# A change to a kernel

A Trainium2 kernel in Tile. Each change is traced through the code before it is run; then its result is given, and at the end why.

## The inputs

From the reference program:

~~~python
D_MODEL = 2048
BATCH = 1
SEQ = 256
DEPTH = 2
HEAD_DIM = 128
MIX_WIDTH = 2048
Q_BLOCK = 128
ROPE_THETA = 10000.0
EPS = 1e-6
MASKED = -1e30
FORCED = 1e9
NSA_HEADS = 8
NSA_KV_GROUPS = 2
NSA_CMP_LEN = 32
NSA_CMP_STRIDE = 16
NSA_CMP_HIDDEN = 256
NSA_SEL_LEN = 64
NSA_SEL_TOPN = 16
NSA_WINDOW = 512
DIFF_HEADS = 4
DIFF_QK_DIM = 64
DIFF_V_DIM = 128
DSA_HEADS = 12
DSA_KV_HEADS = 4
IDX_HEADS = 16
IDX_DIM = 64
DSA_TOPK_MAX = 256
MEM_HEADS = 4
MEM_LEN = 256
EVEN_SPLITS = (
    NSA_HEADS * HEAD_DIM,
    6 * NSA_KV_GROUPS * HEAD_DIM,
    NSA_HEADS * 3,
    NSA_HEADS * HEAD_DIM,
    DIFF_HEADS * 2 * DIFF_QK_DIM,
    DIFF_HEADS * 2 * DIFF_QK_DIM,
    DIFF_HEADS * DIFF_V_DIM,
    DIFF_HEADS * DIFF_V_DIM,
    MEM_HEADS * HEAD_DIM,
    MEM_HEADS * HEAD_DIM,
)
EVEN_IN = sum(EVEN_SPLITS)
ODD_IN = sum(ODD_SPLITS)
DEPTH_2 = 1
POOL_WIDTH = 1024
POOL_WINDOWS = (2, 4, 8, 16)
POOL_GROUPS = len(POOL_WINDOWS)
POOL_GROUP = POOL_WIDTH // POOL_GROUPS
def setup_inputs(seed=0):
    out = dict(first_inputs(seed))
    for name, value in second_inputs(seed + 1).items():
        if name != "x":
            out[name + "_2"] = value
    return out
def setup_inputs(seed=0):
    import zlib
    import numpy as np
    out = dict(_drawn_inputs(seed))
    spreads = {}
    factors = {'norm_gain': 3.049,
     'mem_norm_gain': 8.0,
     'mem_qk_gain': 8.0,
     'nsa_qk_gain': 8.0,
     'diff_qk_gain': 5.539,
     'diff_lambda': 7.103,
     'diff_subln_gain': 6.381,
     'dsa_qk_gain': 8.0,
     'g_mix_2': 4.806,
     'g_cross_2': 8.0,
     'g_mem_2': 8.0,
     'g_ffn_2': 64.0,
     'g_final_2': 7.839}
    for name, (base, spread) in spreads.items():
        noise = np.random.default_rng([zlib.crc32(name.encode()), seed]).standard_normal(out[name].shape)
        drawn = base * np.exp(spread * noise) if base else spread * noise
        out[name] = __import__('jax').numpy.asarray(drawn.astype(out[name].dtype))
    for name, factor in factors.items():
        out[name] = (out[name] * factor).astype(out[name].dtype)
    return out
~~~

## The kernel

This version passes the check below. Parts that the changes do not touch are left out, as marked.

~~~python
from collections import deque
from contextlib import ExitStack
import numpy as np
import concourse.bass as bass
import concourse.tile as tile
from concourse import mybir
from concourse._compat import with_exitstack
F32 = mybir.dt.float32
F32R = mybir.dt.float32r
BF = mybir.dt.bfloat16
I32 = mybir.dt.int32
U32 = mybir.dt.uint32
# ... lines 13 to 18 left out
D = 2048
# ... lines 20 to 24 left out
def _const_layout():
# ... lines 26 to 28 left out
    off, o = {}, 0
    for n, w in items:
        off[n] = (o, w)
        o += w
    return off, o
C_OFF, C_TOT = _const_layout()
def _constants():
# ... lines 36 to 75 left out
    for g, w in enumerate(WINDOWS):
# ... lines 77 to 80 left out
class Piece:
    def __init__(self, gen):
        self.gen, self.wait, self.turn = gen, (), 0
# ... lines 84 to 86 left out
class Flow:
    WINDOW = 4
    def __init__(self):
        self.side = deque()
        self.turn = 0
        self.rate = 3
    def add(self, gen):
        p = Piece(gen)
        self.side.append(p)
        return p
    def pump(self, n=None):
        ready = []
        for p in self.side:
            if p.ready():
                ready.append(p)
                if len(ready) == self.WINDOW:
                    break
        ready.sort(key=lambda p: p.turn)
        for p in ready[:self.rate if n is None else n]:
            self.turn += 1
            p.turn = self.turn
# ... lines 108 to 113 left out
    def need(self, *pieces):
        while not all(p.done for p in pieces):
            assert self.pump(), "side work waits for work that is not there"
        return pieces[0].value if len(pieces) == 1 else [p.value for p in pieces]
@with_exitstack
def stack_kernel(ctx: ExitStack, tc: tile.TileContext, io):
# ... lines 120 to 123 left out
    hp = ctx.enter_context(tc.tile_pool(name="hp", bufs=8))
    W = {"pool": ctx.enter_context(tc.tile_pool(name="wp", bufs=1)), "raw": 4, "hi": 2, "lo": 2}
    lay = ctx.enter_context(ExitStack())
    lc = lay.enter_context(tc.tile_pool(name="lc", bufs=1))
    gp = lc.tile([128, 7, KT], F32, name="gp")
    nc.sync.dma_start(gp, io["gains_p"])
    ident = cp.tile([128, 128], F32, name="ident")
    cst = lc.tile([128, C_OFF["dmul"][0] - 128], F32, name="cst")
# ... lines 132 to 134 left out
    identb = lc.tile([128, 128], BF, name="identb")
    causb = lc.tile([128, 128], BF, name="causb")
    ones = lc.tile([128, 1], F32, name="ones")
# ... lines 138 to 140 left out
    mg = lc.tile([128, 4], F32, name="mg")
    mgain = lc.tile([128, 2], F32, name="mgain")
    def load_consts():
        nc.sync.dma_start(ident, io["consts"][:, :128])
        nc.sync.dma_start(mg, io["mem_gain_p"])
        nc.sync.dma_start(cst, io["consts"][:, 128:C_OFF["dmul"][0]])
# ... lines 147 to 153 left out
    def raw_block(src, pool=None):
        n = src.shape[1]
        if pool is None:
            raw = W["pool"].tile([128, 1024], F32, name="wr", bufs=W["raw"])[:, :n]
        else:
            raw = pool.tile([128, 1024], F32, name="hT")
        nc.sync.dma_start(raw, src)
        return raw
    def split_block(src, lo_eng=None, pool=None, into=None):
        n = src.shape[1]
        raw = raw_block(src, pool)
        hi = into[0] if into else W["pool"].tile([128, 1024], F32R, name="wh", bufs=W["hi"])[:, :n]
        nc.scalar.activation(hi, raw, AF.Copy)
        lo = into[1] if into else W["pool"].tile([128, 1024], F32R, name="wl", bufs=W["lo"])[:, :n]
        (lo_eng or nc.vector).tensor_tensor(lo, raw, hi.bitcast(F32), op=OP.subtract)
        return hi, lo
    ring = [0]
    def new_pair(pool=None):
        if pool is None:
            ring[0] += 1
            pool = hp if (ring[0] - 1) % 13 < 8 else W["yp"]
        return pool.tile([128, 2, 2, 256], F32R, name="hT")
# ... lines 176 to 180 left out
    def split_T(t, src, gain):
        if gain is None:
# ... lines 183 to 188 left out
    def row_scale(A, tot, bank):
        A.rstd = sp.tile([128, 2], F32, name="rstd", bufs=3)
        power_rstd(A.rstd, tot, 1.0 / D)
        pt = bank()
        for tb in range(2):
            nc.tensor.transpose(pt[:, tb * 128:(tb + 1) * 128],
                                A.rstd[:, tb:tb + 1].to_broadcast([128, 128]), ident)
        A.bc = sp.tile([128, 256], F32, name="rbc", bufs=2)
        nc.vector.tensor_copy(A.bc, pt[:, :256])
    class Acts:
        def __init__(self, gsel, pair=new_pair):
# ... lines 200 to 203 left out
        def new(self):
            if len(self.T) % 2 == 0:
                self.two = self.pair()
            self.T.append(self.two[:, len(self.T) % 2])
# ... lines 208 to 221 left out
        for tb in range(2):
# ... lines 223 to 228 left out
    def proj_N(blks, T, psum, order=None):
        P = [psum.tile([128, 512], F32, name="pp") for _ in range(2)]
        order = order or range(len(blks))
        for i, b in enumerate(order):
            hi, lo = split_block(blks[b])
            for part in range(2):
                for j in range(2):
                    h = T[2 * b + j]
                    w = slice(j * 512, (j + 1) * 512)
                    for tb in range(2):
                        t = slice(tb * 128, (tb + 1) * 128)
                        if part == 0:
                            mm(P[tb], h[:, 0, t], hi[:, w], i == 0 and j == 0, False)
                            mm(P[tb], h[:, 1, t], hi[:, w], False, False)
                        else:
                            mm(P[tb], h[:, 0, t], lo[:, w], False, i == len(blks) - 1 and j == 1)
            fl.pump()
        return P
    def proj_T(blks, T, psum, bc, dst):
        out = []
        for u in range(2):
            P = [psum.tile([128, 512], F32, name="pp") for _ in range(2)]
            for b in range(4):
                hi, lo = split_block(blks[4 * u + b])
                for part in range(2):
                    for j in range(4):
                        k = 4 * b + j
                        for c in range(2):
                            w = slice(j * 256 + c * 128, j * 256 + (c + 1) * 128)
                            if part == 0:
                                mm(P[c], hi[:, w], T[k].rearrange("p s t -> p (s t)"), k == 0, False)
                            else:
                                mm(P[c][:, :256], lo[:, w], T[k][:, 0, :], False, k == KT - 1)
# ... lines 262 to 266 left out
            nc.gpsimd.tensor_tensor(o, o, bc[:, None, :].to_broadcast([128, 2, 256]), op=OP.mult)
            out.append(o)
        return out
    def proj_small(src, n, hT, bank):
        hi, lo = [], []
# ... lines 272 to 274 left out
        while k < KT:
            m = min(per, KT - k)
            hi, lo = split_block(src[:, k * n:(k + m) * n])
            for j in range(m):
                w = slice(j * n, (j + 1) * n)
                mm(P, hi[:, w], hT[k][:, 0, :], k == 0, False)
                mm(P, hi[:, w], hT[k][:, 1, :], False, False)
                mm(P, lo[:, w], hT[k][:, 0, :], False, k == KT - 1)
                k += 1
        return P
    def blocks(name, c):
        a = io[name]
        return [a[c, b] for b in range(a.shape[1])]
    def warm_up(bank):
        wa = lc.tile([128, 512], BF, name="wa")
        nc.vector.memset(wa, 0.0)
        wb = lc.tile([128, 1], F32, name="wb")
        nc.scalar.activation(wb, ones, AF.Copy)
        ps = bank()
        for _ in range(12):
            mm(ps, wa[:, :128], wa, True, True)
    with lay:
        W["yp"] = lay.enter_context(tc.tile_pool(name="yp", bufs=5))
# ... lines 298 to 300 left out
        def bank(n=None):
            t = sd.tile([128, 512], F32, name="sd")
            return t if n is None else t.rearrange("p (a b) -> p a b", a=n)
# ... lines 304 to 312 left out
        def evac_N(P, rstd, name="raw"):
            out = []
            for tb in range(2):
                r = t2(name)
                nc.scalar.activation(r, P[tb], AF.Copy, scale=rstd[:, tb:tb + 1])
                out.append(r)
            return out
        def head_rms(raw, nh, dim):
            ss = lc.tile([128, 8], F32, name="hss", bufs=4)
# ... lines 322 to 324 left out
            r = lc.tile([128, 8], F32, name="hr", bufs=4)
            power_rstd(r[:, :nh], ss[:, :nh], 1.0 / dim)
            return r
        def rope(out, raw, cg, sg, nh, dim):
# ... lines 329 to 332 left out
            nc.gpsimd.tensor_tensor(t1, raw, cg[:, None, :].to_broadcast([p, nh, dim]), op=OP.mult)
            nc.vector.tensor_tensor(ta[:, :, :half], raw[:, :, half:],
                                    sg[:, None, :half].to_broadcast([p, nh, half]), op=OP.mult)
            nc.vector.tensor_tensor(ta[:, :, half:], raw[:, :, :half],
                                    sg[:, None, half:].to_broadcast([p, nh, half]), op=OP.mult)
            nc.gpsimd.tensor_tensor(out, t1, ta, op=OP.add)
        def gain_tables(cg, sg, cos, sin, gain, nt, dim):
            p = cos.shape[0]
            half = dim // 2
            g = gain[:p, None, :].to_broadcast([p, nt, dim])
# ... lines 343 to 345 left out
        def transpose4(dst, src, nt, scale=None):
# ... lines 347 to 349 left out
            if scale is None:
# ... lines 351 to 353 left out
        def softmax_rows(S, n, W, sc, mult=None):
            m = lc.tile([128, 2], F32, name="smm", bufs=4)
            nc.vector.tensor_reduce(m[:, :n], S[:, :n, :W], axis=AX.X, op=OP.max)
            nb = lc.tile([128, 2], F32, name="smb", bufs=4)
# ... lines 358 to 362 left out
            l = lc.tile([128, 2], F32, name="sml", bufs=4)
            for j in range(n):
                s = sc if isinstance(sc, float) else sc[:, j:j + 1]
                if mult is None:
# ... lines 367 to 372 left out
            rl = lc.tile([128, 2], F32, name="smr", bufs=4)
# ... lines 374 to 385 left out
        def g_attn_head(qs, ks, sc, masks, causal, mult=None):
            pT = t4("pT").rearrange("p (j s t) -> p j s t", j=2, s=2)
            for tb in range(2):
                W = 128 * (tb + 1) if causal else 256
                t = slice(tb * 128, (tb + 1) * 128)
                S = bank(2)
                for j in range(2):
                    mk = masks(tb) if masks else []
                    mm(S[:, j, :W], qs[j][:, t], ks[j][:, :W], j == 0, j == 1 and not mk)
                    for i, (off, m) in enumerate(mk):
                        mm(S[:, j, off:W], identb, m, False, j == 1 and i == len(mk) - 1)
# ... lines 397 to 413 left out
        def z_in(blks, A):
            out = []
            for z in proj_T(blks, A.T, pp, A.bc, lambda u: t2p("zr")):
# ... lines 417 to 419 left out
                out.append(th)
            return out
        class Mixed:
            def __init__(self, *order):
                self.order = order
                self.T, self.piece = [None] * KT, [None] * KT
            def put(self, k, src, gain=None):
                if k % 2 == 0:
                    self.two = new_pair()
                self.T[k] = self.two[:, k % 2]
# ... lines 430 to 444 left out
        def out_proj(name, Y, src, dst, nxt):
            for c in range(4):
                row = []
                for tb in range(2):
                    t = t2("xc")
                    nc.sync.dma_start(t, src[:, tb, c * 512:(c + 1) * 512])
                    row.append(t)
                P = proj_N(blocks(name, c), Y, pp, Y.order)
# ... lines 453 to 456 left out
        def g_prep(raw, dst, nh, dim, cg=None, sg=None, q_scale=None, rows_scale=False, scale=None, nt=4, rot=None):
            for tb in range(2):
# ... lines 459 to 465 left out
                if cg is not None or rows_scale:
                    src = t2("qro")
                    o3 = src[:, :nh * dim].rearrange("p (h d) -> p h d", h=nh)
                    if cg is not None:
                        rope(o3, r3, cg[:, tb, :], sg[:, tb, :], nh, dim)
                        r3 = o3
                    if rows_scale:
                        nc.gpsimd.tensor_tensor(o3, r3, r[:, :nh, None].to_broadcast([128, nh, dim]), op=OP.mult)
# ... lines 474 to 479 left out
        def mem_kv(layer, A, src=None):
# ... lines 481 to 485 left out
            pk = fl.add(g_prep(raw, kT, 4, 128, rows_scale=True, scale=mgain[:, layer:layer + 1]))
# ... lines 487 to 490 left out
            return kT, v, pk
        def mem_q(blks, A, mem):
            raw = evac_N(proj_N(blks, A.T, pp), A.rstd)
            qT = heads4("mqT")
            qs = lc.tile([128, 2, 4], F32, name="mqs", bufs=2)
# ... lines 496 to 498 left out
            kT, v, pk = mem
            def pair(hh):
                hs = (2 * hh, 2 * hh + 1)
                yield [pq, pk]
# ... lines 503 to 507 left out
        class FromT:
# ... lines 509 to 512 left out
            def load(self):
                if self.n < 8:
# ... lines 515 to 517 left out
                    self.xs.append(t)
                    self.n += 1
            def __getitem__(self, k):
                while len(self.A.T) <= k:
# ... lines 522 to 528 left out
                    if self.acc is None:
# ... lines 530 to 545 left out
        def layer0(la, xdst, nxt):
            M, X = Acts(MG), Acts(NG)
            mem0 = mem_kv(0, M, FromT(M, io["memT"], load_consts))
            xt = FromT(X, io["xT"])
            pe = la.tile([128, 2, 32], F32, name="pe")
            nc.sync.dma_start(pe, io["cmp_pe"])
            w2 = la.tile([128, 2, 2, 128], F32, name="w2")
            nc.sync.dma_start(w2, io["cmp_w2"])
            rows = t2("rows")
            nc.sync.dma_start(rows, io["rows"][:, :512].to_broadcast([128, 512]))
            rows2 = t2("rows")
            nc.sync.dma_start(rows2, io["rows"][:, 512:1024].to_broadcast([128, 512]))
# ... lines 558 to 581 left out
            lm = lc.tile([128, 4], F32, name="lm", bufs=1)
# ... lines 583 to 594 left out
            for kv, rawT in enumerate(proj_T(W_(2), X.T, pp, X.bc, lambda u: t2p("rawT"))):
# ... lines 596 to 598 left out
                for u in range(2):
                    for g in range(2):
                        nc.vector.tensor_tensor(
                            b[:, 16 * u:16 * u + 16, g, :15], r4[:, :, g, u:u + 15],
                            pe[:, kv, 16 * u:16 * u + 16, None].to_broadcast([128, 16, 15]), op=OP.add)
                blk.append(b)
            kcT = la.tile([128, 2, 15], F32, name="kcT")
            vc = la.tile([15, 2, 128], F32, name="vc")
            def compress(kv):
                ph = bank()[:, :256]
                for i in range(8):
                    w = raw_block(io["cmp_w1"][kv, i])
# ... lines 611 to 613 left out
                    for _ in range(3):
# ... lines 615 to 638 left out
                ss = lc.tile([128, 8], F32, name="hss", bufs=4)
# ... lines 640 to 642 left out
                r = lc.tile([128, 8], F32, name="hr", bufs=4)
# ... lines 644 to 646 left out
                nc.gpsimd.tensor_tensor(ko, ko, r[:15, :2, None].to_broadcast([15, 2, 128]), op=OP.mult)
# ... lines 648 to 654 left out
            def kv_sw(c, nm):
                P = proj_N(W_(c), X.T, pp)
                kT[nm], vv[nm] = t2p("kT" + nm), t2p("v" + nm)
                raw = [t2("raw") for _ in range(2)]
# ... lines 659 to 681 left out
            def g_diff(tb):
                yield dP
                W = 128 * (tb + 1)
                t = slice(tb * 128, (tb + 1) * 128)
                o = t2("don").rearrange("p (h d) -> p h d", h=4)
                for hp2 in range(2):
                    ps, rls = [], []
                    for j in range(2):
# ... lines 690 to 696 left out
                        ps.append(p)
                        rls.append(rl)
# ... lines 699 to 722 left out
                nc.vector.tensor_tensor(o, o, r[:, :4, None].to_broadcast([128, 4, 128]), op=OP.mult)
                nc.gpsimd.tensor_tensor(o, o, subg[:, None, :].to_broadcast([128, 4, 128]), op=OP.mult)
# ... lines 725 to 727 left out
            def g_gates(Pg):
# ... lines 729 to 731 left out
                for tb in range(2):
                    pt = bank(4)
                    nc.tensor.transpose(pt[:, 0, :24], gT[:, tb * 128:(tb + 1) * 128], ident[:24, :24])
                    zg = lc.tile([128, 24], F32, name="zg", bufs=2)
# ... lines 736 to 738 left out
            def g_cprob(wait):
                yield wait
                cm = con("cmpmask").rearrange("p (t c) -> p t c", t=2)
                for tb in range(2):
# ... lines 743 to 748 left out
                    nc.vector.tensor_tensor(s, pc3, cm[:, tb, None, :].to_broadcast([128, 8, 15]), op=OP.add)
                    m = lc.tile([128, 8], F32, name="cm", bufs=2)
                    nc.vector.tensor_reduce(m, s, axis=AX.X, op=OP.max)
                    nc.vector.tensor_scalar(m, m, -1e20, None, op0=OP.max)
                    nc.vector.tensor_tensor(s, s, m[:, :, None].to_broadcast([128, 8, 15]), op=OP.subtract)
                    nc.vector.tensor_tensor(s, s, qsc[:, tb, :, None].to_broadcast([128, 8, 15]), op=OP.mult)
# ... lines 755 to 760 left out
                    nc.vector.tensor_tensor(s, s, m[:, :, None].to_broadcast([128, 8, 15]), op=OP.mult)
                    yield
            def g_nsa_head(h, wait):
# ... lines 764 to 766 left out
                for tb in range(2):
                    W = 128 * (tb + 1)
                    t = slice(tb * 128, (tb + 1) * 128)
                    S = bank(2)
                    for j, nm in enumerate(("s", "w")):
# ... lines 772 to 774 left out
                    sc = lc.tile([128, 2], F32, name="nsc", bufs=4)
                    nc.vector.tensor_copy(sc, qsc[:, tb, h:h + 1].to_broadcast([128, 2]))
# ... lines 777 to 783 left out
            def g_nsa_out(h0, pc, heads):
# ... lines 785 to 793 left out
                for hj in range(2):
# ... lines 795 to 797 left out
                    for j, nm in enumerate(("s", "w")):
# ... lines 799 to 805 left out
            def g_zb(zb, on):
                ys = []
                for tb in range(2):
# ... lines 809 to 814 left out
                    ys.append(th)
# ... lines 816 to 835 left out
            gP = fl.add(g_gates(proj_small(io["w_ag"], 24, X.T, bank)))
            nsa_q(1)
            pc = fl.add(g_cprob(cP + qP + [gP]))
            nos = []
            for h0 in range(0, 8, 2):
                hd = [fl.add(g_nsa_head(h, [kP["s"], kP["w"], gP, qP[h // 4]])) for h in (h0, h0 + 1)]
                nos.append(fl.add(g_nsa_out(h0, pc, hd)))
# ... lines 843 to 851 left out
            out_proj("w_out0", Y, io["x"], xdst, nxt)
            return mem1
        def layer1(la, X, mem1, xsrc, xdst, nxt):
            rstd, rbc = X.rstd, X.bc
            rows = t2("rows")
            nc.sync.dma_start(rows[:, :256], io["rows"][:, R_DSA:R_DSA + 256].to_broadcast([128, 256]))
# ... lines 858 to 862 left out
            for o in (0, 128):
# ... lines 864 to 866 left out
                tabs.append((cg, sg))
# ... lines 868 to 870 left out
            def index_q(c):
                raw = evac_N(proj_N(W_(c), X.T, pp), rstd)
                iqT.append(heads4("iqT"))
                iP.append(fl.add(g_prep(raw, iqT[c], 8, 64, c64, s64)))
# ... lines 875 to 897 left out
            iP.append(fl.add(g_index_k(proj_small(io["w_ik"], 80, X.T, bank))))
            index_q(1)
            selb = la.tile([128, 2, 256], BF, name="selb")
            def g_index(tb):
                yield iP
                t = slice(tb * 128, (tb + 1) * 128)
                W = 128 * (tb + 1)
                acc = la.tile([128, 256], F32, name="acc", bufs=2)
                for hh in range(8):
                    Ss = []
                    for j in range(2):
# ... lines 909 to 911 left out
                        Ss.append(S)
# ... lines 913 to 923 left out
                m8 = lc.tile([128, 8], F32, name="m8", bufs=2)
# ... lines 925 to 966 left out
        def mixer(ap2, X, xsrc, xdst, X2, nxt):
            rstd = X.rstd
            posi = lc.tile([128, 2], I32, name="posi", bufs=1)
            nc.sync.dma_start(posi, io["pos"])
            posf = lc.tile([128, 2], F32, name="posf", bufs=1)
            nc.vector.tensor_copy(posf, posi)
            ang = lc.tile([128, 2, 16], F32, name="ang", bufs=1)
# ... lines 974 to 976 left out
            for f, shift in ((0, 0.25), (1, 0.0)):
                kk = lc.tile([128, 2, 16], F32, name="angk", bufs=2)
                rr = lc.tile([128, 2, 16], F32, name="angr", bufs=2)
# ... lines 980 to 991 left out
            nc.sync.dma_start(dmul, io["consts"][:, o:o + 512].rearrange("p (t s) -> p t s", t=2))
# ... lines 993 to 995 left out
            nc.sync.dma_start(psc, io["pool_scale"])
            Y = Mixed(4, 5, 6, 7, 0, 1, 2, 3)
            def part_rope(raw, tb):
# ... lines 999 to 1001 left out
                cb = cs[:, tb, 0, None, :].to_broadcast([128, 4, 16])
                sb = cs[:, tb, 1, None, :].to_broadcast([128, 4, 16])
                for u in range(2):
                    nc.vector.tensor_tensor(a[:, :, 16 * u:16 * u + 16], r3[:, :, 16 * u:16 * u + 16], cb, op=OP.mult)
# ... lines 1006 to 1036 left out
            def pool_in(c):
                pv = evac_N(proj_N(W_(c), X.T, pp), rstd, "dv")
                return pv, raw_block(io["w_pool"][c])
            def g_pool(g, pv, wpl):
                bm = t2p("bm")
                o = C_OFF["pool"][0] + g * 512
                nc.sync.dma_start(bm, io["consts"][:, o:o + 512].rearrange("p (s t) -> p s t", s=2))
# ... lines 1044 to 1076 left out
            FromT(M2, io["mem2T"]).scale()
# ... lines 1078 to 1099 left out
        xd0, xd1 = io["xd0"], io["xd1"]
        X1, XM, XC, XP = Acts(NGM0), Acts(GMIX), Acts(GCROSS), Acts(GFFN, lambda: new_pair(hp))
        with tc.tile_pool(name="ap0", bufs=1) as ap0:
            mem1 = layer0(ap0, xd0, X1)
        with tc.tile_pool(name="ap1", bufs=1) as ap1:
            layer1(ap1, X1, mem1, xd0, xd1, XM)
        with tc.tile_pool(name="ap2", bufs=1) as ap2:
            mixer(ap2, XM, xd1, xd0, XC, XP)
        hT, rbc = XP.T, XP.bc
    peer(nc, tc, io, xd1, hT, rbc, hp, sp, W, ident, mm, split_block, proj_T, blocks, power_rstd, new_pair)
ND = 4
NC = 128 - ND
FIRST = (0, 76)
SECOND = (26, 103)
def peer(nc, tc, io, xd, hT, rbc, hp, sp, W, ident, mm, split_block, proj_T, blocks, power_rstd, new_pair):
    cd = io["cd"]
    with ExitStack() as es:
        pk = es.enter_context(tc.tile_pool(name="pk", bufs=1, reuse_waits="tile"))
# ... lines 1118 to 1128 left out
        nc.sync.dma_start(iota, io["consts"][:, o:o + 128])
        sk = carve(256).rearrange("p (a k) -> p a k", a=2)
        nc.sync.dma_start(sk, io["sub_keys"])
        eT = pk.tile([128, 2, 256], F32, name="eT")
        gP = pk.tile([128, 3, 256], F32, name="gP")
        iob = pk.tile([128, 128], BF, name="iob")
        ust = pk.tile([128, 128], BF, name="ust")
        oneb = pk.tile([128, 1], BF, name="oneb")
        row = pk.tile([128, 1], F32, name="row")
        posi = pk.tile([128, NC], I32, name="posi")
        more = pk.tile([1, 4], F32, name="more")
        flag = pk.tile([1, 1], I32, name="flag")
# ... lines 1141 to 1145 left out
        with ExitStack() as pu_stack:
# ... lines 1147 to 1150 left out
            for c in range(4):
                for q in proj_T(blocks("w_pq", c), hT, pu, rbc,
                                lambda u: carve(512).rearrange("p (j t) -> p j t", j=2)):
                    qT += [q[:, 0, :], q[:, 1, :]]
            stiles = [carve(512).rearrange("p (h k) -> p h k", h=4) for _ in range(4)]
            s2 = [carve(128) for _ in range(2)]
            cands = [carve(256) for _ in range(4)]
            v12 = [[carve(128).rearrange("p (h k) -> p h k", h=8) for _ in range(2)] for _ in range(2)]
            i12 = [[carve(128).rearrange("p (h k) -> p h k", h=8) for _ in range(2)] for _ in range(2)]
            f12 = [[carve(128).rearrange("p (h k) -> p h k", h=8) for _ in range(2)] for _ in range(2)]
            scv = [carve(128).rearrange("p (h k) -> p h k", h=8) for _ in range(2)]
            sci = [carve(128).rearrange("p (h k) -> p h k", h=8) for _ in range(2)]
            c12 = [[carve(128).rearrange("p (h k) -> p h k", h=8) for _ in range(2)] for _ in range(2)]
            e12 = [[carve(128).rearrange("p (h k) -> p h k", h=8) for _ in range(3)] for _ in range(2)]
            oh = [carve(1024).rearrange("p (h k i) -> p h k i", h=4, k=16) for _ in range(2)]
            gt = [carve(16) for _ in range(2)]
            gb = [carve(128).bitcast(BF).rearrange("p (a k) -> p a k", a=2) for _ in range(2)]
            gr = [carve(128) for _ in range(2)]
# ... lines 1169 to 1177 left out
            def topk_steps():
                n = 0
                for tb in range(2):
                    t = slice(tb * 128, (tb + 1) * 128)
                    for hg in range(2):
                        st = []
                        for a in range(2):
# ... lines 1185 to 1189 left out
                            st.append(s)
                        n += 1
                        for h in range(4):
# ... lines 1193 to 1196 left out
                            nc.gpsimd.tensor_tensor(
                                cd_.rearrange("p (i j) -> p i j", i=16),
                                v12[tb][0][:, hh, :, None].to_broadcast([128, 16, 16]),
                                v12[tb][1][:, hh, None, :].to_broadcast([128, 16, 16]), op=OP.add)
# ... lines 1201 to 1208 left out
                    io16 = iota[:, None, None, :16].to_broadcast([128, 4, 16, 16])
                    for a in range(2):
                        for hg in range(2):
                            hs = slice(4 * hg, 4 * hg + 4)
                            w = oh[hg]
                            nc.vector.tensor_tensor(w, c12[tb][a][:, hs, :, None].to_broadcast([128, 4, 16, 16]), io16,
                                                    op=OP.is_equal)
                            nc.gpsimd.tensor_tensor(w, w, f12[tb][a][:, hs, None, :].to_broadcast([128, 4, 16, 16]),
# ... lines 1217 to 1220 left out
                    nc.vector.tensor_tensor(gate, scv[tb], scv[tb][:, :, 0:1].to_broadcast([128, 8, 16]), op=OP.subtract)
# ... lines 1222 to 1225 left out
                    nc.vector.tensor_tensor(gate, gate, den[:, 8:, None].to_broadcast([128, 8, 16]), op=OP.mult)
# ... lines 1227 to 1229 left out
                    nc.vector.tensor_copy(eT[:, :, t], pt[:, :2, :])
                    g0, r = gb[tb], gr[tb]
                    nc.vector.tensor_copy(g0[:, 0, :], pt[:, 2, :])
                    nc.vector.tensor_copy(gP[:, 0, t], g0[:, 0, :])
                    nc.vector.tensor_tensor(r, pt[:, 2, :], gP[:, 0, t], op=OP.subtract)
                    yield
                    nc.vector.tensor_copy(g0[:, 1, :], r)
                    nc.vector.tensor_copy(gP[:, 1, t], g0[:, 1, :])
                    nc.vector.tensor_tensor(gP[:, 2, t], r, gP[:, 1, t], op=OP.subtract)
                    yield
            def u_block(e2, nt, pool_lo, pool_end=True):
                end = nc.gpsimd if pool_end else nc.vector
                P = pu.tile([128, 512], F32, name="pp")
                for b in range(2):
                    hi, lo = split_block(io["w_u"][e2, b], nc.gpsimd if pool_lo and b else None)
                    for j in range(8):
                        k = 8 * b + j
                        mm(P, hi[:, j * 128:(j + 1) * 128], hT[k].rearrange("p s t -> p (s t)"), k == 0, False)
                    for j in range(8):
                        k = 8 * b + j
                        mm(P[:, :256], lo[:, j * 128:(j + 1) * 128], hT[k][:, 0, :], False, k == KT - 1)
                a = pk.tile([128, 256], F32, name="ua", bufs=2)
# ... lines 1252 to 1263 left out
            while not done:
                u_block(n0, 0, True)
                n0 += 1
                for _ in range(per):
# ... lines 1268 to 1274 left out
            def g_quad(q4, n):
                ps = pq.tile([128, 4, 128], F32, name="pq")
                for u in range(4):
                    t = 4 * q4 + u
                    w = pk.tile([128, 4, 128], BF, name="oh", bufs=3)
                    nc.vector.tensor_scalar(w[:, 0, :], iob, eT[:, 0, t:t + 1], None, op0=OP.is_equal)
                    for a in range(3):
                        nc.vector.tensor_scalar(w[:, 1 + a, :], iob, eT[:, 1, t:t + 1], gP[:, a, t:t + 1],
                                                op0=OP.is_equal, op1=OP.mult)
                    for a in range(3):
                        mm(ps[:, u, :], w[:, 0, :], w[:, 1 + a, :], u == 0 and a == 0, u == 3 and a == 2)
                    mm(cnt[:, t // 128, :], w[:, 0, :], w[:, 1, :], t == 0, t == 255)
                t4 = slice(4 * q4, 4 * q4 + 4)
                v = ps.rearrange("p t e -> p e t")
                nc.vector.tensor_tensor(C[:, :n, t4], C[:, :n, t4], v[:, :n], op=OP.mult)
                if n < 128:
                    nc.scalar.activation(C[:, n:, t4], v[:, n:], AF.Copy)
            def places():
                tmp = W["pool"].tile([128, 1024], F32, name="wr", bufs=W["raw"])
                M = tmp[:, :256].bitcast(BF).rearrange("p (c e) -> p c e", c=4)
                T = tmp[:, 256:512].bitcast(BF).rearrange("p (c e) -> p c e", c=4)
                X = tmp[:, 512:1024].rearrange("p (c e) -> p c e", c=4)
                e = slice(0, NC)
                nc.vector.tensor_scalar(X[:, :2, e], cnt[:, :, e], 0.0, None, op0=OP.is_gt)
                nc.vector.tensor_tensor(M[:, 1, e], X[:, 0, e], X[:, 1, e], op=OP.mult)
                nc.vector.tensor_tensor(M[:, 0, e], X[:, 0, e], M[:, 1, e], op=OP.subtract)
                nc.vector.tensor_tensor(M[:, 2, e], X[:, 1, e], M[:, 1, e], op=OP.subtract)
                nc.vector.tensor_tensor(X[:, 2, e], X[:, 0, e], M[:, 2, e], op=OP.add)
                nc.vector.tensor_scalar(M[:, 3, e], X[:, 2, e], -1.0, 1.0, op0=OP.mult, op1=OP.add)
                pt = pq.tile([128, 4, 128], F32, name="pq")
                for c in range(4):
                    mm(pt[:NC, 0, c:c + 1], M[:, c, e], oneb, c == 0, c == 3)
                nc.vector.tensor_copy(T[:NC], pt[:NC, 0, :4, None].to_broadcast([NC, 4, 128]))
                ps = pq.tile([128, 4, 128], F32, name="pq")
                for c in range(4):
                    mm(ps[:, c, e], ust, M[:, c, e], c == 0, False)
                    for d in range(c):
                        mm(ps[:, c, e], T[:NC, d, :], oneb[:NC].to_broadcast([NC, NC]), False, False)
                    mm(ps[:, c, e], T[:NC, c, :], ust[:NC, e], False, c == 3)
                nc.vector.tensor_tensor(X[:, :, e], M[:, :, e], ps[:, :, e], op=OP.mult)
                at = tmp[:, 256:256 + NC]
                nc.vector.tensor_reduce(at, X[:, :, e].rearrange("p c e -> p e c"), axis=AX.X, op=OP.add)
                nc.vector.tensor_copy(posi, at)
                nc.vector.tensor_scalar(more[:, 0:1], ps[:1, 1, 0:1], -1.0, 128.0 * SECOND[0], op0=OP.mult, op1=OP.add)
                nc.vector.tensor_scalar(more[:, 1:2], ps[:1, 2, 0:1], -128.0 * FIRST[1], None, op0=OP.add)
                nc.vector.tensor_scalar(more[:, 2:3], ps[:1, 3, 0:1], -128.0 * SECOND[1], None, op0=OP.add)
                nc.vector.tensor_reduce(more[:, 3:4], more[:, 0:3], axis=AX.X, op=OP.max)
                nc.vector.tensor_scalar(flag, more[:, 3:4], 0.0, None, op0=OP.is_gt)
            sent = [0]
            def send(e2):
                i = nc.gpsimd.indirect_dma_start(cd, bass.IndirectOffsetOnAxis(posi[:, e2:e2 + 1], 0), C[:, e2, :],
                                                 None).ins
                tc.declare_no_dep(i, group="rows", reason="every row has a place of its own")
                tc.add_to_no_dep_group("rows", i)
                sent[0] += 1
            q4, q_end = 0, 98
            for e2 in range(n0, 128):
                u_block(e2, 4 * q4, False, q4 < 64)
                while q4 < 64 and q4 * (q_end - n0) < 64 * (e2 + 1 - n0):
                    g_quad(q4, e2 + 1)
                    q4 += 1
                    if q4 == 64:
                        places()
                if q4 == 64:
                    for _ in range(6):
                        if sent[0] < min(e2, NC):
                            send(sent[0])
            while sent[0] < NC:
                send(sent[0])
            assert q4 == 64
        py_pool = es.enter_context(tc.tile_pool(name="py", bufs=1, space=PSUM, reuse_waits="tile"))
        py = [[None] * 4 for _ in range(2)]
        for d in (2, 3, 0, 1):
            for tb in range(2):
                py[tb][d] = py_pool.tile([128, 512], F32, name=f"py{tb}{d}")
        def halves(dst, src):
            nc.scalar.activation(dst[:, 0, :], src, AF.Copy)
            nc.vector.tensor_tensor(dst[:, 1, :], src, dst[:, 0, :].bitcast(F32), op=OP.subtract)
        def product(c2, b, hi, lo, tbs, first=False, off=0):
            for tb in tbs:
                t = slice(tb * 128 - off, (tb + 1) * 128 - off)
                for j in range(2):
                    o = py[tb][2 * b + j]
                    w = slice(j * 512, (j + 1) * 512)
                    mm(o, c2[:, 0, t], hi[:, w], first, False)
                    mm(o, c2[:, 1, t], hi[:, w], False, False)
            for tb in tbs:
# ... lines 1362 to 1383 stand in the diff
                product(c2, b, hi, lo, (0, 1), first=i == 0)
# ... lines 1385 to 1396 stand in the diff
                off = 128 * tbs[0]
                halves(c2[:, :, :128], c[:, off:off + 128])
            return c2, v, off
        def packed(j, tbs):
            c2, v, off = fetch(j, tbs)
            for b in range(2):
                hi, lo = split_half(v, b)
                product(c2, b, hi, lo, tbs, off=off)
        def halves_of(j):
            return tuple(tb for tb, (a, z) in enumerate((FIRST, SECOND)) if a <= j < z)
# ... lines 1407 to 1441 stand in the diff
                    hi, lo = ws[c // 2]
                    w = slice(c % 2 * 512, (c % 2 + 1) * 512)
                    mm(py[tb][c], c2[:, 0, t], hi[:, w], False, False)
                    mm(py[tb][c], c2[:, 1, t], hi[:, w], False, False)
                    mm(py[tb][c], c2[:, 0, t], lo[:, w], False, i == 1)
                nc.vector.tensor_tensor(y[:, c, :], y[:, c, :], py[tb][c], op=OP.add)
                junk = sp.tile([128, 512], BF, name="junk", bufs=1)
                nc.scalar.activation(junk, y[:, c, :], AF.Square, accum_out=ss[:, c:c + 1])
            for c in (0, 2):
                nc.vector.tensor_tensor(y[:, c, :], y[:, c, :], g[:, c, :], op=OP.mult)
            tot = sp.tile([128, 2], F32, name="xtot", bufs=2)[:, :1]
            nc.vector.tensor_reduce(tot, ss, axis=AX.X, op=OP.add)
# ... lines 1454 to 1465 stand in the diff
        m, e = np.frexp(rest)
        c = float(np.ldexp(np.floor(np.ldexp(m, 9)), int(e) - 9))
        out.append(c)
        rest -= c
    out.append(float(np.float32(rest)))
    return out
def _blocks(w, cols, turned=()):
    w = np.asarray(w)
    def chunk(c, n):
        return w[:, c:c + n].reshape(-1, 1024 // n, 128, n).transpose(0, 2, 1, 3).reshape(-1, 128, 1024)
    return np.stack([np.concatenate([chunk(c, 256), chunk(c + 256, 256)]) if i in turned else chunk(c, 512)
                     for i, c in enumerate(cols)])
def _prep(inp):
    a = {}
    def rows(v):
        return np.ascontiguousarray(v.reshape(2, 128, D).transpose(1, 0, 2))
    def pk(v):
        return v.reshape(KT, 128).T
    def colsT(v):
        return v.T.reshape(4, 4, 128, 256).transpose(0, 2, 1, 3).reshape(4, 128, 1024)
    a["x"] = rows(inp["x"][0])
    a["xT"] = colsT(inp["x"][0])
    a["memT"] = colsT(inp["mem"][0])
    a["mem2T"] = colsT(inp["mem_2"][0])
    a["consts"] = _constants()
    a["gains_p"] = np.stack([pk(inp["norm_gain"][0]), pk(inp["norm_gain"][1]), pk(inp["mem_norm_gain"]),
                             pk(inp["g_mix_2"][0]), pk(inp["g_cross_2"][0]), pk(inp["g_mem_2"][0]),
                             pk(inp["g_ffn_2"][0])], 1)
    a["mem_gain_p"] = np.ascontiguousarray(inp["mem_qk_gain"].reshape(4, 128).T)
    a["rows"] = np.concatenate([inp["nsa_qk_gain"][0].ravel(), inp["diff_qk_gain"][0].ravel(),
                                inp["diff_subln_gain"][0].ravel(), inp["diff_lambda"][0].ravel(),
                                inp["dsa_qk_gain"][0].ravel()])[None]
    wm = inp["mem_w_kv"]
    a["w_mem"] = np.concatenate([_blocks(wm[0], (0, 512)), _blocks(wm[1], (0, 512))])
    a["w_cross"] = np.concatenate([_blocks(inp["w_ck_2"][0], (0,), (0,)), _blocks(inp["w_cv_2"][0], (0,)),
                                   _blocks(inp["w_cq_2"][0], (0,), (0,))])
    we = inp["even_w_in"][0]
    a["w_even"] = _blocks(we, (1536, 2048, 1024, 0, 512, 5656, 3608, 4120, 4632, 2584, 3096, 5144, 6168), (2, 9, 10, 12))
    a["w_ag"] = np.ascontiguousarray(we[:, 2560:2584].reshape(KT, 128, 24).transpose(1, 0, 2)).reshape(128, KT * 24)
    a["w_out0"] = _blocks(inp["w_out"][0], (0, 512, 1024, 1536))
    a["cmp_w1"] = np.ascontiguousarray(
        inp["nsa_cmp_w1"][0].reshape(2, 8, 4, 128, 256).transpose(0, 1, 3, 2, 4)).reshape(2, 8, 128, 1024)
    a["cmp_w2"] = np.ascontiguousarray(inp["nsa_cmp_w2"][0].reshape(2, 2, 128, 128).transpose(2, 0, 1, 3))
    a["cmp_pe"] = np.ascontiguousarray(inp["nsa_cmp_pos"][0].transpose(2, 0, 1))
    wo = inp["odd_w_in"][0]
    a["w_odd"] = _blocks(wo, (2560, 3072, 1536, 2048, 0, 512, 1024, 3664, 4176, 4688, 5200, 5712), (7, 8, 9, 11))
    a["w_ik"] = np.ascontiguousarray(wo[:, 3584:3664].reshape(KT, 128, 80).transpose(1, 0, 2)).reshape(128, KT * 80)
    a["w_out1"] = _blocks(inp["w_out"][1], (0, 512, 1024, 1536))
    a["w_in2"] = _blocks(inp["w_in_2"][0], range(0, 4096, 512))
    a["w_pool"] = np.ascontiguousarray(
        inp["w_pool_2"][0].reshape(2, 2, 2, 128, 256).transpose(0, 3, 1, 2, 4)).reshape(2, 128, 1024)
    a["pool_scale"] = np.ascontiguousarray(inp["pool_scale_2"][0].reshape(8, 128).T)
    a["pos"] = np.ascontiguousarray(inp["positions_2"][0].reshape(2, 128).T)
    a["w_out2"] = _blocks(inp["w_out_2"][0], (0, 512, 1024, 1536))
    a["w_co"] = _blocks(inp["w_co_2"][0], (0, 512, 1024, 1536))
    a["w_pq"] = _blocks(inp["w_pq_2"][0], (0, 512, 1024, 1536), range(4))
    a["sub_keys"] = np.ascontiguousarray(np.stack([inp["sub_keys_1_2"][0].T, inp["sub_keys_2_2"][0].T], 1))
    a["w_u"] = np.ascontiguousarray(
        inp["w_u_2"][0].reshape(128, 128, 2, 8, 128).transpose(1, 2, 4, 3, 0)).reshape(128, 2, 128, 1024)
    a["w_v"] = inp["w_v_2"][0].reshape(128, 128, D).transpose(1, 0, 2).reshape(128 * 128, D)
    a["g_final"] = inp["g_final_2"][None]
    return {k: np.ascontiguousarray(v) for k, v in a.items()}
def build(arrays):
    import concourse.bacc as bacc
    nc = bacc.Bacc("TRN2", target_bir_lowering=False, num_devices=1)
    io = {k: nc.dram_tensor(k, v.shape, mybir.dt.from_np(v.dtype), kind="ExternalInput").ap()
          for k, v in arrays.items()}
    for nm in ("xd0", "xd1"):
        io[nm] = nc.dram_tensor(nm, (128, 2, D), F32, kind="Internal").ap()
    io["cd"] = nc.dram_tensor("cd", (128 * NC, 257), F32, kind="Internal").ap()
    io["out"] = nc.dram_tensor("out_0_dram", (128, 2, D), F32, kind="ExternalOutput").ap()
    with tile.TileContext(nc, schedule_with_timeline_sim=True) as tc:
        stack_kernel(tc, io)
    return nc
def kernel(**inputs):
    from concourse.bass_utils import run_bass_kernel_spmd
    arrays = _prep({k: np.asarray(v) for k, v in inputs.items()})
    nc = build(arrays)
    r = run_bass_kernel_spmd(nc, [arrays], core_ids=[0])
    return r.results[0]["out_0_dram"].transpose(1, 0, 2).reshape(1, 256, D)
~~~

## The check

Each version is built for the chip and then run in the instruction-level simulator with its race detector on. The run must end, and the outputs must be finite and agree with the reference within bounds. A version can fail by a data race, a semaphore race, a deadlock, NaN or inf, wrong values, a read of memory that it has not written, or a refusal by the build. The simulator fills memory that was never written with NaN and refuses most reads of bytes that still belong to an earlier tile. Tile gives a tile its slot at its first write; tiles of one tag take their slots in the order in which the code first writes them, while other ready work may be reordered; a deadlock over slots is found when the kernel is built.

## Change 1, to the kernel above

~~~diff
--- before.py
+++ after.py
@@ -1362,22 +1362,33 @@
                 t = slice(tb * 128 - off, (tb + 1) * 128 - off)
                 for j in range(2):
                     mm(py[tb][2 * b + j], c2[:, 0, t], lo[:, j * 512:(j + 1) * 512], False, False)
+        turn = [0, 0]
         def split_half(v, b, into=None):
             src = v[:, b * 1024:(b + 1) * 1024]
-            hi = into[0] if into else W["pool"].tile([128, 1024], F32R, name="wh", bufs=W["hi"])
+            i = turn[0]
+            turn[0] += into is None
+            hi = into[0] if into else hp.tile([128, 1024], F32R, name="hT")
             nc.scalar.activation(hi, src, AF.Copy)
-            lo = into[1] if into else W["pool"].tile([128, 1024], F32R, name="wl", bufs=W["lo"])
+            if into:
+                lo = into[1]
+            elif i % 3 < 2:
+                lo = W["pool"].tile([128, 1024], F32R, name="wr", bufs=W["raw"])
+            else:
+                lo = W["pool"].tile([128, 1024], F32R, name="wl", bufs=W["lo"])
             nc.vector.tensor_tensor(lo, src, hi.bitcast(F32), op=OP.subtract)
             return hi, lo
-        two = [None, 0]
-        def pair_place():
-            if two[1] % 2 == 0:
-                two[0] = new_pair(hp)
-            two[1] += 1
-            return two[0][:, (two[1] - 1) % 2]
+        def c_place():
+            i = turn[1] % 4
+            turn[1] += 1
+            if i < 2:
+                return pk.tile([128, 2, 256], F32R, name="c2", tag=("eT", "gP")[i])
+            if i == 2:
+                two.append(hp.tile([128, 2, 2, 256], F32R, name="hT"))
+            return two[-1][:, i % 2]
+        two = []
         more_reg = nc.values_load(flag[0:1, 0:1], min_val=0, max_val=1)
         for i, e2 in enumerate(range(NC, 128)):
-            c2 = pk.tile([128, 2, 256], F32R, name="c2", tag=("eT", "gP")[i]) if i < 2 else pair_place()
+            c2 = c_place()
             halves(c2, C[:, e2, :256])
             for b in range(2):
                 hi, lo = split_block(io["w_v"][e2 * 128:(e2 + 1) * 128, b * 1024:(b + 1) * 1024])
@@ -1385,12 +1396,12 @@
         c_stack.close()
         vp = es.enter_context(tc.tile_pool(name="vp", bufs=1, reuse_waits="tile"))
         wide = io["w_v"]
-        def fetch(j, tbs):
-            c = vp.tile([128, 257], F32, name="cb", bufs=8)
+        def fetch(j, tbs, into=None):
+            c = vp.tile([128, 257], F32, name="cb", bufs=11)
             nc.sync.dma_start(c, cd[j * 128:(j + 1) * 128, :])
-            v = vp.tile([128, 2048], F32, name="vb", bufs=8)
+            v = vp.tile([128, 2048], F32, name="vb", bufs=10)
             nc.gpsimd.indirect_dma_start(v, None, wide, bass.IndirectOffsetOnAxis(c[:, 256:257].bitcast(I32), 0))
-            c2, off = pair_place(), 0
+            c2, off = into or c_place(), 0
             if len(tbs) == 2:
                 halves(c2, c[:, :256])
             else:
@@ -1407,35 +1418,33 @@
         one = [j for j in range(NC) if len(halves_of(j)) == 1]
         both = [j for j in range(NC) if len(halves_of(j)) == 2]
         last_js, both = both[-2:], both[:-2]
-        order = []
+        order, both = both[:4], both[4:]
         while one or both:
             if one and len(one) >= len(both):
                 order.append(one.pop(0))
             else:
                 order.append(both.pop(0))
-        xg = vp.tile([128, 3, D], F32, name="xg")
-        for i, j in enumerate(order):
-            if i == len(order) - 12:
-                for tb in range(2):
-                    nc.sync.dma_start(xg[:, tb, :], xd[:, tb, :])
-                nc.sync.dma_start(xg[:, 2, :], io["g_final"].to_broadcast([128, D]))
-            if i == len(order) // 2:
-                with tc.If(more_reg, preferred_fallthrough_block=False):
-                    for r in range(NC):
-                        tbs = tuple(tb for tb in range(2) if tb not in halves_of(r))
-                        if tbs:
-                            packed(r, tbs)
+        for j in order:
             packed(j, halves_of(j))
         last = []
         for i, j in enumerate(last_js):
-            c2, v, _ = fetch(j, (0, 1))
+            c2, v, _ = fetch(j, (0, 1), vp.tile([128, 2, 256], F32R, name="lc", bufs=2))
             last.append((c2, [split_half(v, b, [vp.tile([128, 1024], F32R, name="lw", bufs=8) for _ in range(2)])
                               for b in range(2)]))
-        g = xg[:, 2, :].rearrange("p (c n) -> p c n", c=4)
+        xg = []
+        for src in (xd[:, 0, :], xd[:, 1, :], io["g_final"].to_broadcast([128, D])):
+            xg.append(vp.tile([128, D], F32, name="xg", tag="vb", bufs=10))
+            nc.sync.dma_start(xg[-1], src)
+        with tc.If(more_reg, preferred_fallthrough_block=False):
+            for r in range(NC):
+                tbs = tuple(tb for tb in range(2) if tb not in halves_of(r))
+                if tbs:
+                    packed(r, tbs)
+        g = xg[2].rearrange("p (c n) -> p c n", c=4)
         rs = []
         for tb in range(2):
             t = slice(tb * 128, (tb + 1) * 128)
-            y = xg[:, tb, :].rearrange("p (c n) -> p c n", c=4)
+            y = xg[tb].rearrange("p (c n) -> p c n", c=4)
             ss = sp.tile([128, 2, 4], F32, name="xss", bufs=5)[:, 0, :]
             for c in range(4):
                 for i, (c2, ws) in enumerate(last):
@@ -1454,12 +1463,12 @@
             rs.append(sp.tile([128, 2], F32, name="rstd", bufs=3)[:, :1])
             power_rstd(rs[tb], tot, 1.0 / D)
         for tb in range(2):
-            y = xg[:, tb, :].rearrange("p (c n) -> p c n", c=4)
+            y = xg[tb].rearrange("p (c n) -> p c n", c=4)
             for c in (0, 2):
                 nc.scalar.activation(y[:, c, :], y[:, c, :], AF.Copy, scale=rs[tb])
                 nc.vector.scalar_tensor_tensor(y[:, c + 1, :], y[:, c + 1, :], rs[tb], g[:, c + 1, :],
                                                op0=OP.mult, op1=OP.mult)
-                nc.sync.dma_start(io["out"][:, tb, c * 512:(c + 2) * 512], xg[:, tb, c * 512:(c + 2) * 512])
+                nc.sync.dma_start(io["out"][:, tb, c * 512:(c + 2) * 512], xg[tb][:, c * 512:(c + 2) * 512])
 def _two_pi():
     out, rest = [], 2.0 * np.pi
     for _ in range(3):
~~~

### Trace

1. Hunks in order.
 - `split_half` moves `hi` from tag `wh` to `hp` tag `hT`. `lo` goes to tag `wr` on two calls of three and to `wl` on the third.
 - `pair_place` becomes `c_place`: tags `eT`, `gP`, then the two halves of one `hT` pair.
 - The loop over `range(NC, 128)` uses `c_place`.
 - `fetch` gains `into`; `cb` goes from 8 to 11 bufs and `vb` from 8 to 10.
 - `order` starts with four two-half blocks. The `xg` tile and the mid-loop `tc.If` leave the loop.
 - The last two blocks put `c2` into a new tag `lc` with 2 bufs.
 - `xg` becomes three tiles of tag `vb`, loaded before the `tc.If`, which now sits after `last` is built.
 - The tail indexes `xg[tb]` and `xg[2]`.

2. Names and shapes. `two = []` follows the `def` of `c_place` but precedes its first call, and `turn` is set before both users. Every printed `pair_place` use is replaced. `hp.tile([128, 2, 2, 256])` indexed `[:, i % 2]` is `[128, 2, 256]`, as `halves` and `product` expect. `hi` is `[128, 1024]` F32R, 4096 bytes, equal to a pair's 2·2·256·4 = 4096. A `wr` slot is 1024·4 = 4096 bytes, which holds `lo`. Tag `gP` is sized by `[128, 3, 256]`, so a `[128, 2, 256]` `c2` fits; `eT` matches exactly.

3. First loop, NC = 124, e2 = 124..127. The calls return tag `eT`, tag `gP`, pair half 0 and pair half 1. `i` in that loop is local, so `first=i == 0` still marks the opening product of each bank. `split_block` there still uses `wr`, `wh` and `wl`, and `split_half` is not called. Tags `eT` and `gP` held tiles read by `g_quad`, and those readers precede this loop. Each of these two tags has one buffer, so a new tile waits for the release of the old one.

4. Block counts. With FIRST (0, 76) and SECOND (26, 103), single-half blocks are 0..25 and 76..102, 26 + 27 = 53. Two-half blocks are 26..75, 50 of them. `last_js` takes 74 and 75, leaving 48. `order` is 26..29, then 53 and 44 mixed: 4 + 53 + 44 = 101. The `while` pops one list each trip and ends with both empty. No block is lost or doubled: 101 + 2 = 103, and 103..123 belong only to the `If`.

5. Does `c_place` lose phase across the `If`? Before it there are 4 + 101 = 105 calls, because the last two blocks pass `into`. 105 % 4 = 1, so the last ordinary call took `eT`, and the first inside the `If` takes `gP`. The next appends a fresh pair inside the `If`. No pair opened outside is half used inside. The `If` makes 26 + 27 + 21 = 74 calls, ending at 179 % 4 = 3, with the last pair's second half never written and never read. That suspicion closes on the counts.

6. Can `hT` slots lock up? Eight slots. A packed pass writes `c2`, then `hi` for b = 0 and `hi` for b = 1. At phase 2 a pair takes one slot and holds it through phase 3, across four `hi` tiles. Each `hi` is released by its `product`, which needs only its own `lo` and `c2`. At most one pair is pinned between neighbours, so seven slots rotate. The earlier holders are the XP pairs, last read in `u_block`, before these products.

7. `lo` tags. Calls 0, 1, 2, 3 take `wr`, `wr`, `wl`, `wr`. The printed counts are raw 4 and lo 2. All earlier `wr` users, including `tmp` in `places`, finish without needing a later `lo`. With `into`, `turn[0] += into is None` adds 0 and `lo = into[1]`; the phase does not matter there. The operands are legal: ScalarE and VectorE write SBUF, and TensorE reads F32R weights from SBUF as before.

8. Partial halves. For a one-half block, `halves(c2[:, :, :128], ...)` writes columns 0..127, and `product` reads `t` less `off`, giving 0..127. For block 26 all 256 columns are written and read. No unwritten column of a reused tile reaches the PE.

9. Space in `vp`. `cb` grows by 3·1028 = 3084 bytes, `vb` by 2·8192 = 16384, and `lc` adds 2·2048 = 4096: 23564 in all. The removed `xg` held 3·2048·4 = 24576. The net is −1012 bytes. Even with `cb` rounded to 1152 the growth is 23936, still below 24576.

10. Does the new `xg` in tag `vb` deadlock? First writes of `vb` run: 101 ordinary, 2 last, 3 `xg`, then 74 in the `If`. The last two `v` tiles are released once `split_half` has written `lw` (2 blocks × 2 halves × 2 = 8 tiles, 8 bufs). The `xg` DMAs on sync wait for slots freed by earlier `packed` passes, whose `cb` loads were issued on sync before them. Inside the `If`, three slots stay pinned until the output DMA, leaving seven. The 74 fetches turn over those seven, each `v` freed by its own `split_half`. This holds if slots come from whichever are free; a strict rotation would make the eighth `If` tile wait on `xg`, whose readers follow the `If`. Allocation is from a free pool, so seven slots suffice.

11. Other tiles live over the `If` include `lc` two of two, `lw` eight of eight, and the eight `py` banks. No `packed` call inside requests `lc` or `lw`. `cb`, `hT`, `wr`, `wl`, `eT` and `gP` have only holders whose readers come earlier.

12. PSUM sums. The `If` products use `first=False` with no stop flag, and they now precede the final matmuls that set stop at `i == 1`. Every contribution is in before `y + py[tb][c]`. The Trainium skill's PSUM page says a matmul without `first_mm` adds where the bit is set; each bank was opened by the e2 = 124 product across its 512 columns. Its TensorE page says matmuls complete in program order, so the bank sums keep their sequence. Reordering blocks changes rounding only.

13. Tail reads. `xg[0]` and `xg[1]` are filled from `xd[:, 0, :]` and `xd[:, 1, :]`, and `xg[2]` from `g_final` broadcast to `[128, D]`, each in full before `y` and `g` are read. The output slice `xg[tb][:, c * 512:(c + 2) * 512]` has the old shape. `into or c_place()` needs only that a tile object tests true; no printed line makes it false.

14. Removed waits. Tile generates the dependencies of the moved loads. `cd` reads still follow the `send` writes through the tracked DRAM tensor; the no-dependency group covers only the scatters among themselves.

15. Weighing. No fault follows from the printed lines. The riskiest new access is `xg` sharing tag `vb` while 74 later tiles of that tag pass through the `If`; the ten slots of `bufs=10` less three, drawn from a free pool, close it. A deadlock there is the main remaining doubt. The forecast is that the version should pass.

Verdict before the run: it passes the check (chance of passing: 77 in 100).

### Result

The version deadlocked.

~~~text
DeadlockException: Deadlock detected!
Tile vb_27066 (needed by I-27063, BassTileConditionalBlock from kernel.py::1438) is waiting for a slot of tag 'vb' (without tag= or offset=, a tile's tag is its name) of pool 'vp' (bufs=10); only 3 of that tag's slots are held (by xg_27057, xg_27059, xg_27061), but this control-flow block can't start until as many are free as its body uses.
If the tiles on a line above must be live at the same time, raise bufs= for their tag or give some of them another tag.
  line 1552, in kernel: nc = build(arrays)
  line 1546, in build: with tile.TileContext(nc, schedule_with_timeline_sim=True) as tc:
~~~

## Trying a fix

The message says the conditional block cannot start until as many `vb` slots are free as its body uses; `xg_27057`, `xg_27059` and `xg_27061` hold three of the ten. The body calls `packed` 26 + 27 + 21 = 74 times, and each `fetch` takes a `vb` tile, so seven free slots evidently do not meet the block's claim. The three `xg` loads precede `with tc.If(...)`, but their readers, `y` and `g` in the tail, follow it. The block waits for slots that are released only after it. The change set this off by giving `xg` the tag `vb` and loading it first; step 10 wrongly let seven suffice. All ten slots must be free at the block's start. Loading `xg` after it gives that and keeps both the sharing and `bufs=10`. `lc` and `lw` also live across the block, but its body takes neither.

~~~diff
--- before.py
+++ after.py
@@ -1432,8 +1432,4 @@
             last.append((c2, [split_half(v, b, [vp.tile([128, 1024], F32R, name="lw", bufs=8) for _ in range(2)])
                               for b in range(2)]))
-        xg = []
-        for src in (xd[:, 0, :], xd[:, 1, :], io["g_final"].to_broadcast([128, D])):
-            xg.append(vp.tile([128, D], F32, name="xg", tag="vb", bufs=10))
-            nc.sync.dma_start(xg[-1], src)
         with tc.If(more_reg, preferred_fallthrough_block=False):
             for r in range(NC):
@@ -1441,4 +1437,8 @@
                 if tbs:
                     packed(r, tbs)
+        xg = []
+        for src in (xd[:, 0, :], xd[:, 1, :], io["g_final"].to_broadcast([128, D])):
+            xg.append(vp.tile([128, D], F32, name="xg", tag="vb", bufs=10))
+            nc.sync.dma_start(xg[-1], src)
         g = xg[2].rearrange("p (c n) -> p c n", c=4)
         rs = []
~~~

The 103 `vb` tiles before the block are released by `split_half`, none of whose work needs the block, so all ten slots can be free. Afterwards `xg` takes three slots with no rival. Space is unchanged. The block's other tags, `cb`, `hT`, `wr`, `wl`, `eT` and `gP`, have no holder read after it: 105 `c_place` calls end past a finished pair. A second fault hidden by the first, in those tags or in the new order, is the remaining risk, and it looks small. Chance of passing: 88 in 100.

The patched version passed the check.

The run confirms that loading `xg` after the block closes the deadlock, and the check finds no second fault behind it; the patched version was not run on a chip. The patch cures the fault and gives up the loads ahead of the block. "All ten slots must be free" is not shown: the runs show that seven are too few. A separate tag for `xg`, with `vb` at `bufs=7`, fits the same space.

## Why change 1 failed

The message gives the deciding rule: a control-flow block starts only when as many slots of a tag are free as its body uses for the tiles that are first written in it. Tile schedules the instructions inside an `If` as one unit, so the seven free slots, which could have rotated in straight-line code, were too few. Before the change `xg` had a tag of its own, and the `vb` tiles written ahead of the block had no reader after it.

On a chip. The build stops while the instructions are being ordered, so no program exists and nothing reaches a chip.

The trace in hindsight. Step 10 went wrong. It named the right tiles and counted "three slots stay pinned until the output DMA, leaving seven", then closed with "Allocation is from a free pool, so seven slots suffice". That assumed that the block's tiles draw slots one at a time, like straight-line code. That Tile schedules an `If` as a discrete unit should have raised the question of whether its slots are claimed before it starts. Step 15 named the deadlock as the main doubt but repeated the closure.

Step 11 said that the listed tags "have only holders whose readers come earlier", without asking what the block needs free at entry. The patched version leaves those tags as they were and passes, so they held no second deadlock.

Step 9's space sums and the block counts of steps 4 and 5 hold.

To carry over. When tiles are moved into a tag that a `tc.If` body also allocates from, check whether any of them is live across the block: the build wants the slots its body uses for the tiles first written in it free before it starts, so spare slots that would rotate in straight-line code may not do.
